# A change to a kernel

A Trainium2 kernel in raw Bass. Each change is traced through the code before it is run; then its result is given, and at the end why.

## The inputs

From the reference program:

~~~python
D_MODEL = 1024
BATCH = 1
SEQ = 256
DEPTH = 2
N_A_LAYERS = DEPTH // 2
N_B_LAYERS = DEPTH - N_A_LAYERS
D_FF = 2816
EPS = 1e-6
NEG = -1e30
M_HEADS = 8
M_DV = D_MODEL // M_HEADS
M_DQK = M_DV // 2
M_CHUNK = 64
N_QH = 16
N_KVH = 4
HEAD_DIM = 64
CMP_BLOCK = 32
CMP_STRIDE = 16
CMP_HIDDEN = 256
SEL_BLOCK = 64
SEL_TOPK = 16
WINDOW = 512
Q_BLOCK = 64
FORCE_SCORE = 1e4
N_MIXERS = 4
BLOCK_Q = 128
LN_EPS = 1e-5
RMS_EPS = 1e-6
DN_ALPHA = (2 * DEPTH) ** 0.25
DN_BETA = (8 * DEPTH) ** -0.25
ROPE_THETA = 500000.0
ROPE_FRACTION = 4
FOX_HEADS = 8
FOX_HEAD_DIM = D_MODEL // FOX_HEADS
DSA_HEADS = 8
DSA_HEAD_DIM = D_MODEL // DSA_HEADS
DSA_ROPE_DIM = DSA_HEAD_DIM // ROPE_FRACTION
DSA_NOPE_DIM = DSA_HEAD_DIM - DSA_ROPE_DIM
DSA_KV_RANK = 128
IDX_HEADS = 8
IDX_DIM = 64
IDX_ROPE_DIM = IDX_DIM // ROPE_FRACTION
TOPK_MAX = 256
RWKV_HEAD_DIM = 64
RWKV_HEADS = D_MODEL // RWKV_HEAD_DIM
RWKV_DECAY_LORA = 64
RWKV_AAA_LORA = 64
RWKV_GN_EPS = 64e-5
RET_HEADS = 4
def setup_inputs(seed=0):
    out = dict(first_inputs(seed))
    for name, value in second_inputs(seed + 1).items():
        if name != "x":
            out[name + "_2"] = value
    return out
def setup_inputs(seed=0):
    import zlib
    import numpy as np
    out = dict(_drawn_inputs(seed))
    spreads = {}
    factors = {'ffn_norm': 2.954,
     'a_g_head': 5.048,
     'kv_norm': 8.0,
     'cmp_pe': 8.0,
     'k_norm': 8.0,
     'b_q_norm': 8.0,
     'dsa_kv_norm_g_2': 8.0}
    for name, (base, spread) in spreads.items():
        noise = np.random.default_rng([zlib.crc32(name.encode()), seed]).standard_normal(out[name].shape)
        drawn = base * np.exp(spread * noise) if base else spread * noise
        out[name] = jnp.asarray(drawn.astype(out[name].dtype))
    for name, factor in factors.items():
        out[name] = (out[name] * factor).astype(out[name].dtype)
    return out
~~~

## The kernel

This version passes the check below. Parts that the changes do not touch are left out, as marked.

~~~python
from contextlib import ExitStack
import numpy as np
import concourse.bass as bass
from concourse import mybir
F32 = mybir.dt.float32
F32R = mybir.dt.float32r
U32 = mybir.dt.uint32
I32 = mybir.dt.int32
ALU = mybir.AluOpType
ACT = mybir.ActivationFunctionType
AX = mybir.AxisListType.X
P = 128
D = 1024
T = 256
KT = D // P
# ... lines 16 to 26 left out
HEADS = 8
# ... lines 28 to 67 left out
        return [(rows(w, 0, KT, c0, n), KT * n)]
    return [(rows(w, 4 * a, 4, c0, n), 4 * n) for a in range(2)]
def out_pieces(w):
    return [(rows(w, 2 * a, 2, 0, D), 2 * D) for a in range(4)]
def program(nc, a, out):
    A_CHUNK, B_CHUNK = "A", "B"
    stages = {
        "mlstm": (a["a_w_in"][0], [(A_CHUNK, 2048, 16), (A_CHUNK, 2064, 512), (A_CHUNK, 2576, 512),
# ... lines 76 to 84 stand in the diff
    order = ["ffn0", "mlstm", "mlstm_out", "ffn1", "kv", "ffn2", "nsa", "nsa_out", "ffn3",
             "fox", "fox_out", "dsa", "dsa_out"]
    outs = {"mlstm_out": a["a_w_out"][0], "nsa_out": a["b_w_out"][0], "fox_out": a["fox_w_out_2"],
            "dsa_out": a["dsa_w_out_2"]}
    first_piece, first_chunk, pieces = {}, {}, []
    n_chunks = 0
    for name in order:
        first_piece[name] = len(pieces)
        first_chunk[name] = n_chunks
# ... lines 94 to 97 left out
        else:
            w, chunks = stages[name]
# ... lines 100 to 103 left out
    with ExitStack() as ctx:
# ... lines 105 to 149 left out
        arena = sb("arena", [P, AW])
# ... lines 151 to 213 left out
        f_qT, f_kT, f_v, f_gate, d_sel = carve(0, 2048, 2048, 2048, 2048, 384)
        f_qT = f_qT.rearrange("p (k t) -> p k t", k=KT)
        f_kT = f_kT.rearrange("p (k t) -> p k t", k=KT)
        f_v = f_v.rearrange("p (s d) -> p s d", s=NT)
        f_gate = f_gate.rearrange("p (k t) -> p k t", k=KT)
        f_cm = xs[:, :, :].rearrange("p t d -> p (t d)").rearrange("p (h s) -> p h s", h=HEADS)
        z_mix = scr[:, :].rearrange("p (k t) -> p k t", k=KT)
        f_f = n_cm[:, 0:16].rearrange("p (t c) -> p t c", t=NT)
# ... lines 222 to 264 left out
        chunk_act = sem("chunk_act")
        chunk_dve = sem("chunk_dve")
# ... lines 267 to 285 left out
        pv_done = sem("pv_done")
        z_raw = sem("z_raw")
# ... lines 288 to 304 left out
        turns = ["ffn0", "mlstm", "mlstm_out", "ffn1", "kv", "ffn2", "nsa", "ffn3", "fox", "dsa"]
# ... lines 306 to 308 left out
        comes_from = {"mlstm": "ffn0", "ffn1": "mlstm_out", "kv": "ffn1", "ffn2": "ffn1", "nsa": "ffn2",
                      "ffn3": "nsa_out", "fox": "ffn3", "dsa": "ln0"}
        then_turns = {"ffn0": "mlstm", "mlstm_out": "ffn1", "ffn1": "kv", "ffn2": "nsa", "nsa_out": "ffn3",
                      "ffn3": "fox"}
        whole_banks = ("fox", "dsa")
# ... lines 314 to 338 left out
        unit0 = {"nsa": 0, "fox": 16, "dsa": 20}
        units = {"nsa": [(t, g, b) for t in range(NT) for g in range(KVH) for b in range(2)],
                 "fox": [(t, g, 0) for t in range(NT) for g in range(2)],
                 "dsa": [(t, g, 0) for t in range(NT) for g in range(2)]}
        unit_t = [t for st in ("nsa", "fox", "dsa") for t, _, _ in units[st]]
        zstage = {"nsa": 0, "fox": 1, "dsa": 2}
# ... lines 345 to 351 left out
        def chunk_end(stage, c):
            return first_piece[stage] + sum(2 if n * KT > PIECE else 1 for _, _, n in stages[stage][1][:c + 1])
        def piece_end(stage):
            later = [p for p in first_piece.values() if p > first_piece[stage]]
            return min(later) if later else NP
# ... lines 357 to 361 left out
        def cmp_piece(kv):
            return first_piece["ffn2"] + in_piece(2, cmp_after[kv]) + 2
        def out_of(f, i):
            return 3 * i + 4 + inserted(f, i + 2) if i < NI - 1 else 3 * i + 2 + inserted(f, NI)
        def turn_bank(name, t, w):
            if name == "mlstm_out":
                return 4 + 2 * t + w
            return w if t and name != "dsa" else 6 + w
        q_bank = (0, 1, 4, 5)
# ... lines 371 to 377 stand in the diff
            return P * j if i < 2 else place(j, T)
        def place(j, w):
            return 512 * (j % 2) + w * (j // 2)
        index_parts = [(0, (0, 2, 4, 6)), (0, (1, 3, 5, 7)), (1, (0, 2)), (1, (4, 6)), (1, (1, 3)), (1, (5, 7))]
        def second_tiles(u):
            return sum(unit_t[:u + 1])
        O_ps = PS[:, 6:8, :].rearrange("p b (k t) -> p (b k) t", t=P)
# ... lines 385 to 387 left out
        def _(sp):
# ... lines 389 to 392 left out
            for name in order:
                p0 = first_piece[name]
                if not name.startswith("ffn"):
                    for p in range(p0, piece_end(name)):
# ... lines 397 to 444 left out
        def _(pool):
# ... lines 446 to 471 left out
            for i, name in enumerate(["fox_out", "dsa_out"]):
# ... lines 473 to 481 left out
        def _(pe):
# ... lines 483 to 497 left out
            def turn_h(name, t, w):
                if name == "ffn2" and t:
                    pe.wait_ge(chunk_act, first_chunk["kv"] + 3)
                    pe.wait_ge(chunk_dve, first_chunk["kv"] + 3)
# ... lines 502 to 546 left out
            def ffn(f, during=None):
                name = f"ffn{f}"
                p0, n0 = first_piece[name], f * NI
# ... lines 550 to 612 left out
                in_half(NI - 1, 0)
                in_half(NI - 1, 1)
                out_step(NI - 2, lambda: turn_g(NI - 1))
                out_step(NI - 1)
            def chunk(stage, c, then=None):
                kind, _, n = stages[stage][1][c]
                q = first_chunk[stage] + c
# ... lines 620 to 626 stand in the diff
                ps = [(end - 1, 8)] if whole else [(end - 2, 4), (end - 1, 4)]
                pe.wait_ge(lo_done, end)
                if c == 0:
                    banks = []
                    for w in range(2):
                        wh, wl = parts_n(end - 1, 8, n) if whole else parts_n(end - 2 + w, 4, n)
                        k0 = 4 * w if whole else 0
# ... lines 634 to 647 left out
                tiles = range(NT) if kind == A_CHUNK else range(n // P)
                for m in tiles:
                    for i, (p, kn) in enumerate(ps):
                        wh, wl = parts_n(p, kn, n)
                        if kind == A_CHUNK:
# ... lines 653 to 671 left out
            def out_part(name, t, i):
                p = first_piece[name] + i
# ... lines 674 to 687 left out
            def out_stage(name, between=None):
                for t in range(NT):
                    if name != "mlstm_out":
                        pe.wait_ge(z_ready, 2 * zstage[name[:3]] + t + 1)
                    for i in range(4):
                        out_part(name, t, i)
                        if t == 0 and i == 1 and between:
                            between()
                        if t == 1 and i == 2 and name in then_turns:
                            for w in range(2):
                                turn_h(then_turns[name], 0, w)
# ... lines 699 to 706 left out
            def attend(stage, scores, values, finish=None):
                todo, u0 = units[stage], unit0[stage]
                def score(i):
                    t, g, b = todo[i]
                    u, w = u0 + i, P * (todo[i][0] + 1)
                    if i >= 2:
                        pe.wait_ge(masked, 4 * (u - 1))
                    bank = PS[:, 2 * (u % 2):2 * (u % 2) + 2, :].rearrange("p b n -> p (b n)")
                    for j in range(4):
                        last = scores(bank[:, place(j, w):place(j, w) + w], t, g, b, j, w)
                    last.then_inc(s_ready, 1)
                def turn_p(i):
                    u, t = u0 + i, todo[i][0]
                    pe.wait_ge(scaled, 4 * (u + 1))
                    if u:
                        pe.wait_ge(pt_act, u)
                    if second_tiles(u - 1) and u:
                        pe.wait_ge(pt_dve, second_tiles(u - 1))
                    for s in range(t + 1):
                        for j in range(4):
                            last = tr(PS[:, 4 + s, j * P:j * P + P], t_S[:, u % 2, j, s * P:s * P + P], ident)
                    last.then_inc(pt_ps, 1)
                def value(i):
                    u, (t, g, b) = u0 + i, todo[i]
                    pe.wait_ge(pt_act, u + 1)
                    if t:
                        pe.wait_ge(pt_dve, second_tiles(u))
                    if i and todo[i - 1][0] != t:
                        if finish:
                            finish(0)
                        pe.wait_ge(z_ready, 2 * zstage[stage] + 1)
                    values(t, g, b, t_PT[:, u % 2, :, :, :]).then_inc(pv_done, 1)
                score(0)
                for i in range(len(todo)):
                    if i + 1 < len(todo):
                        score(i + 1)
                    if i:
                        value(i - 1)
                    turn_p(i)
                value(len(todo) - 1)
            def attend_four(stage, scores, values, fill, uv=None):
                u0, name = unit0[stage], f"{stage}_out"
                def score(i):
                    t, g = i // 2, i % 2
                    w = P * (t + 1)
                    if t:
                        pe.wait_ge(masked, 4 * (u0 + 2))
                        pe.wait_ge(chunk_dve, first_chunk[stage] + len(stages[stage][1]))
# ... lines 755 to 770 left out
                def value(i):
# ... lines 772 to 775 left out
                    values(t, g, 0, t_PT[:, u % 2, :, :, :]).then_inc(pv_done, 1)
# ... lines 777 to 803 left out
            def per_head_values(V):
                def values(t, g, b, PT):
                    for j in range(4):
                        for s in range(t + 1):
                            last = mm(O_ps[:, 4 * g + j, :], V(s, 4 * g + j), PT[:, s, j, :],
                                      start=s == 0, stop=s == t, skip_group_check=True)
                    return last
                return values
# ... lines 812 to 822 left out
            pe.wait_ge(chunk_act, first_chunk["mlstm"] + 1)
            pe.wait_ge(chunk_dve, first_chunk["mlstm"] + 1)
# ... lines 825 to 835 left out
            chunk("mlstm", 4)
# ... lines 837 to 845 left out
            chunk("mlstm", 5)
            for j in range(2, 4):
                rows_of_heads(f"m_M{j}", grow[3], j)
            chunk("mlstm", 6)
# ... lines 850 to 866 left out
            pe.wait_ge(chunk_act, first_chunk["mlstm"] + 7)
            pe.wait_ge(chunk_dve, first_chunk["mlstm"] + 7)
# ... lines 869 to 877 left out
            out_stage("mlstm_out")
            ffn(1)
            chunk("kv", 0)
            chunk("kv", 1)
            chunk("kv", 2, "ffn2")
# ... lines 883 to 945 left out
            for c in range(3):
                chunk("nsa", c)
# ... lines 948 to 974 left out
            def n_values(t, g, b, PT):
                if b == 0:
                    for jj in range(2):
                        mm(O_ps[:, 2 * g + jj, :], VB[:, g, jj, :], n_cpT[:, t, g, :], start=jj == 0, stop=False,
                           skip_group_check=True)
                for s in range(t + 1):
                    for par_ in range(2):
                        last = mm(O_ps[64 * par_:64 * par_ + 64, 2 * g:2 * g + 2, :],
                                  VTS[:, b, s, HD * g:HD * g + HD], PT[:, s, par_:4:2, :], start=False,
                                  stop=b == 1 and s == t, skip_group_check=True)
                return last
# ... lines 986 to 1020 stand in the diff
                for c in range(3):
                    n, end = stages["dsa"][1][c][2], chunk_end("dsa", c)
                    if t == 0:
                        pe.wait_ge(lo_done, end)
                    for i in range(2):
                        if t == 0 and c == 2 and i == 1:
                            for w in range(2):
# ... lines 1028 to 1053 left out
            chunk("dsa", 3)
# ... lines 1055 to 1076 left out
            chunk("dsa", 4)
            pe.wait_ge(q_norm, 2)
            pe.wait_ge(chunk_act, first_chunk["dsa"] + 4)
            pe.wait_ge(chunk_dve, first_chunk["dsa"] + 4)
# ... lines 1081 to 1103 left out
            def uv(t):
                pe.wait_ge(ol_ready, t + 1)
                for hh in range(HEADS):
                    last = mm(O_ps[:, hh, :], d_wuv[:, hh, :], d_ol[:, hh, :], start=True, stop=True,
                              skip_group_check=True)
                last.then_inc(uv_done, 1)
            attend_four("dsa", d_scores, per_head_values(lambda s, hh: d_ckr[:, s, 0:P]), lambda: chunk("dsa", 5), uv)
        @block.scalar
        def _(act):
# ... lines 1113 to 1119 left out
            def hi(p, n=PIECE):
                act.wait_ge(landed[p % SLOTS], 32 * (p // SLOTS + 1))
                A(whi[:, p % SLOTS, 0:n], raw[:, p % SLOTS, 0:n], ACT.Copy).then_inc(hi_done, 1)
            def split_to(p_end):
                for p in range(split[0], min(p_end, NP)):
                    hi(p, pieces[p][1] if pieces[p] else PIECE)
                split[0] = max(split[0], min(p_end, NP))
# ... lines 1127 to 1132 left out
            def x_hi(name, t):
                for w in range(2):
                    act.wait_ge(turned, 4 * turns.index(name) + 2 * t + w + 1)
                    if name in gains:
                        for k in range(4):
                            last = A(XH[:, 4 * w + k, t * P:t * P + P], PS[:, turn_bank(name, t, w), k * P:k * P + P], ACT.Identity,
                                     scale=par[:, gains[name] + 4 * w + k:gains[name] + 4 * w + k + 1])
                    else:
                        last = A(XH[:, 4 * w:4 * w + 4, t * P:t * P + P],
                                 PS[:, turn_bank(name, t, w), :].rearrange("p (k t) -> p k t", k=4), ACT.Copy)
                    last.then_inc(turned_hi, 1)
            def turn(name, out=None):
                if out:
                    split_to(piece_end(out) + AHEAD - 1)
# ... lines 1147 to 1149 left out
                if out:
                    split_to(piece_end(out) + AHEAD)
# ... lines 1152 to 1156 left out
            def ffn(f, during=None):
                p0, n0 = first_piece[f"ffn{f}"], f * NI
                def exps(t, i):
# ... lines 1160 to 1163 left out
                    A(ffe[:, t, :], PS[:, 4 + t, 0:FC], ACT.Sigmoid, scale=rn[:, t:t + 1]).then_inc(exp_done, 1)
                def g_hi(i):
                    act.wait_ge(g_turned, n0 + i + 1)
                    to = GHz if i == NI - 1 else GH
                    A(to[:, :, :].rearrange("p k t -> p (k t)"), PS[:, 6, :], ACT.Copy).then_inc(gh_done, 1)
# ... lines 1169 to 1186 left out
            def even_bank(stage, c):
                split_to(min(chunk_end(stage, c) + AHEAD, first_piece["dsa_out"] + (4 if c == 5 else 1))
                         if stage == "dsa" else chunk_end(stage, c) + AHEAD)
                act.wait_ge(chunk_ps, first_chunk[stage] + c + 1)
                return bank_of(stage, c, 0)
# ... lines 1192 to 1194 left out
            def two(x):
                return x.rearrange("p (m t) -> p m t", m=2)
            def attend(stage, finish):
                todo, u0 = units[stage], unit0[stage]
                def exps(i):
                    u, w = u0 + i, P * (todo[i][0] + 1)
                    for j in range(4):
                        c = 4 * u + j
                        act.wait_ge(masked, c + 1)
                        A(t_S[:, u % 2, j, 0:w], t_S[:, u % 2, j, 0:w], ACT.Exp, scale=-1.0, bias=nmin[:, c:c + 1],
                          accum_out=zsum[:, c:c + 1]).then_inc(expd, 1)
                exps(0)
                for i in range(len(todo)):
                    if i + 1 < len(todo):
                        exps(i + 1)
                    act.wait_ge(pt_ps, u0 + i + 1)
                    A(t_PT[:, (u0 + i) % 2, 0, :, :].rearrange("p j t -> p (j t)"), PS[:, 4, :], ACT.Copy)\
                        .then_inc(pt_act, 1)
                    if i and todo[i - 1][0] != todo[i][0]:
                        finish(0, u0 + i)
                finish(1, u0 + len(todo))
            def exps_four(stage, i):
                u, w = unit0[stage] + i, P * (i // 2 + 1)
                for j in range(4):
                    c = 4 * u + j
                    act.wait_ge(masked, c + 1)
                    A(t_S[:, u % 2, j, 0:w], t_S[:, u % 2, j, 0:w], ACT.Exp, scale=-1.0, bias=nmin[:, c:c + 1],
                      accum_out=zsum[:, c:c + 1]).then_inc(expd, 1)
            def first_of_pt(stage, i):
                u = unit0[stage] + i
                act.wait_ge(pt_ps, u + 1)
                A(t_PT[:, u % 2, 0, :, :].rearrange("p j t -> p (j t)"), PS[:, 4 + i if i < 2 else 4, :], ACT.Copy)\
                    .then_inc(pt_act, 1)
            def z_parts(stage):
                def finish(t, _):
                    act.wait_ge(z_raw, 2 * (zstage[stage] - 1) + t + 1)
                    A(XH[:, :, t * P:t * P + P], z_mix, ACT.Copy).then_inc(z_hi, 1)
                return finish
# ... lines 1233 to 1239 left out
            split_to(1)
            x_hi("ffn0", 1)
            split_to(2)
# ... lines 1243 to 1249 left out
            o = even_bank("mlstm", 0)
            A(m_g[:, 0, :], o[:, 0:16], ACT.Identity, scale=rn[:, 0:1]).then_inc(chunk_act, 1)
            for c in (1, 2):
                o = even_bank("mlstm", c)
                A(m_og[:, 0, 512 * (c - 1):512 * c], o, ACT.Identity, scale=rn[:, 0:1]).then_inc(chunk_act, 1)
# ... lines 1255 to 1257 left out
            def log_forget(n):
                act.wait_ge(for_act, for_act_no[f"abs{n}"])
                A(grow[2], grow[2], ACT.Sigmoid, scale=-1.0).then_inc(by_act, 1)
            log_forget(0)
            act.wait_ge(chunk_act, first_chunk["mlstm"] + 3)
            act.wait_ge(chunk_dve, first_chunk["mlstm"] + 3)
            A(m_og, m_og, ACT.Sigmoid).then_inc(by_act, 1)
            o = even_bank("mlstm", 3)
            A(m_v[:, 0, 0:4, 0:P], o.rearrange("p (h d) -> p h d", h=4), ACT.Identity, scale=r2[:, 0:1]).then_inc(chunk_act, 1)
            o = side("m_floor")
            A(m_floor, o[:, 0:16].rearrange("p (t h) -> p t h", t=NT), ACT.Exp, scale=-1.0).then_inc(side_act, 1)
            o = even_bank("mlstm", 4)
            A(m_v[:, 0, 4:8, 0:P], o.rearrange("p (h d) -> p h d", h=4), ACT.Identity, scale=r2[:, 0:1]).then_inc(chunk_act, 1)
            def decay(j):
                o = side(f"m_M{j}")
                act.wait_ge(side_dve, looks(side_no["m_a"], "dve"))
                for i in range(2):
                    hh = 2 * j + i
                    A(m_E[:, hh, 0:T], o[:, i * T:i * T + T], ACT.Sigmoid, scale=-1.0, bias=m_a[:, 0, hh:hh + 1])
                    last = A(m_E[:, hh, T:384], o[:, i * T + P:i * T + T], ACT.Sigmoid, scale=-1.0,
# ... lines 1278 to 1281 left out
            o = even_bank("mlstm", 5)
            A(m_qT[:, 0:2, :], two(o), ACT.Copy).then_inc(chunk_act, 1)
            decay(2)
            decay(3)
            o = even_bank("mlstm", 6)
            A(m_kT[:, 0:2, :], two(o), ACT.Copy).then_inc(chunk_act, 1)
# ... lines 1288 to 1301 left out
            o = even_bank("kv", 0)
            A(v_cd[:, 0, :, :, :], dup8(o), ACT.Identity, scale=rn[:, 0:1]).then_inc(chunk_act, 1)
            def kv_halves(c):
                o = even_bank("kv", c)
                A(v_k[:, c - 1, 0, :, :], o[:, 0:256].rearrange("p (h d) -> p h d", h=KVH), ACT.Identity, scale=rn[:, 0:1])
                A(VTS[:, c - 1, 0, :], o[:, 256:512], ACT.Identity, scale=rn[:, 0:1]).then_inc(chunk_act, 1)
            def shifted(name, c):
                o = side(name)
                A(v_ct[0:64, 2 * c:2 * c + 2, :], two(o)[0:64, :, :], ACT.Copy)
                A(v_ct[64:128, 2 * c:2 * c + 2, 0:T - 1], two(o)[64:128, :, 1:T], ACT.Copy).then_inc(side_act, 1)
# ... lines 1312 to 1314 left out
            def block_hi(kv):
# ... lines 1316 to 1320 left out
                A(FH[:, :, :, 0:NCMP], v_fs, ACT.Copy).then_inc(by_act, 1)
# ... lines 1322 to 1324 left out
            def compressing(i, t):
# ... lines 1326 to 1329 left out
                elif t == 0 and i in (2, 3):
                    c = 2 * (i - 2)
                    o, b = side(f"kt{c}"), i - 2
                    A(KTS[:, b, 0:2, :], two(o), ACT.Identity, scale=par[:, R_KN + 1 + b:R_KN + 2 + b]).then_inc(side_act, 1)
# ... lines 1334 to 1337 left out
                elif (i, t) == (5, 1):
                    o = side("c0T")
                    A(v_scT[:, :, :].rearrange("p k m -> p (k m)"), o[:, 0:256], ACT.Copy).then_inc(side_act, 1)
# ... lines 1341 to 1344 left out
                elif (i, t) == (8, 1):
                    o = side("c1T")
                    for k in range(2):
                        src = o[:, k * P:k * P + P].rearrange("p (g n) -> p g n", g=KVH)
                        last = A(v_rep[:, k, :, :, :], src.unsqueeze(2).to_broadcast([P, KVH, 4, 32]), ACT.Copy)
# ... lines 1350 to 1353 left out
            for c in (0, 1):
                o = even_bank("nsa", c)
                A(xs[:, 0, 512 * c:512 * c + 512], o, ACT.Identity, scale=rn[:, 0:1]).then_inc(chunk_act, 1)
            o = even_bank("nsa", 2)
            A(n_gt[:, 0, :], o[:, 0:48], ACT.Identity, scale=rn[:, 0:1]).then_inc(chunk_act, 1)
            act.wait_ge(chunk_act, first_chunk["nsa"] + 3)
            act.wait_ge(chunk_dve, first_chunk["nsa"] + 3)
            A(n_gt, n_gt, ACT.Sigmoid).then_inc(by_act, 1)
            for j in (0, 2):
                act.wait_ge(q_ps, j + 1)
                A(n_qT[:, 2 * j:2 * j + 2, :], two(PS[:, 4 + j, :]), ACT.Identity, scale=qgain[:, 0:1])\
                    .then_inc(qT_act, 1)
            act.wait_ge(cs_neg, 1)
            A(n_cs, n_cs, ACT.Exp, scale=-1.0).then_inc(cs_exp, 1)
            act.wait_ge(cs_ps, 3)
            A(n_cpT[:, 0, :, :].rearrange("p g q -> p (g q)"), PS[:, 4, :], ACT.Copy).then_inc(cs_exp, 1)
            def n_finish(t, u):
                act.wait_ge(pv_done, u)
                A(XH[:, :, t * P:t * P + P], O_ps, ACT.Copy).then_inc(z_hi, 1)
            attend("nsa", n_finish)
            turn("ffn3", "nsa_out")
# ... lines 1375 to 1402 stand in the diff
                    .then_inc(by_act, 1)
            first = first_piece["dsa"]
            split_to(first + 3)
            deviation("ln0", 0)
            x_hi("dsa", 0)
            split_to(first + 5)
            deviation("ln0", 1)
            split_to(first + 7)
            x_hi("dsa", 1)
            act.wait_ge(chunk_ps, first_chunk["dsa"] + 1)
            A(d_ckr[:, 0, 0:160], PS[:, dsa_bank(0, 0), 0:160], ACT.Copy)
            A(d_qi[:, 0, 0:212], PS[:, dsa_bank(0, 0), 160:372], ACT.Copy).then_inc(chunk_act, 1)
            act.wait_ge(chunk_ps, first_chunk["dsa"] + 2)
            A(d_qi[:, 0, 212:512], PS[:, dsa_bank(1, 0), 0:300], ACT.Copy)
            A(d_kiwi[:, 0, 0:72], PS[:, dsa_bank(1, 0), 300:372], ACT.Copy).then_inc(chunk_act, 1)
            act.wait_ge(chunk_ps, first_chunk["dsa"] + 3)
            A(xs[:, 0, 0:512], PS[:, dsa_bank(2, 0), :], ACT.Copy).then_inc(chunk_act, 1)
            split_to(first + 8)
            o = side("wuk0")
            A(d_wukT[:, 0:4, :].rearrange("p h c -> p (h c)"), o, ACT.Copy).then_inc(side_act, 1)
            split_to(first + 9)
            o = side("qi0")
            A(d_qiT[:, 0:2, :], two(o), ACT.Copy).then_inc(side_act, 1)
            o = even_bank("dsa", 3)
            A(xs[:, 0, 512:1024], o, ACT.Copy).then_inc(chunk_act, 1)
            o = side("ki_ckv")
            A(d_kiT, o[:, 0:T], ACT.Copy)
            A(d_ckvT, o[:, T:2 * T], ACT.Identity, scale=par[:, R_CKV:R_CKV + 1]).then_inc(side_act, 1)
            def index_relu(i):
# ... lines 1432 to 1434 left out
                A(S_idx[:, i % 2, :], o, ACT.Relu, scale=0.125).then_inc(side_act, 1)
            for i in range(4):
                index_relu(i)
            split_to(first + 13)
            silu_sigmoid("dsa", 4, 0)
            for j in (0, 2):
                act.wait_ge(q_ps, 4 + j + 1)
                A(d_qT[:, 2 * j:2 * j + 2, :], two(PS[:, q_bank[j], :]), ACT.Copy, scale=-float(P) ** -0.5)\
# ... lines 1443 to 1445 left out
            for j in (0, 2):
                o = side(f"ql{j}")
                A(d_ql[:, 2 * j:2 * j + 2, :], two(o), ACT.Copy).then_inc(side_act, 1)
            exps_four("dsa", 0)
            exps_four("dsa", 1)
            silu_sigmoid("dsa", 5, 4)
            first_of_pt("dsa", 0)
            first_of_pt("dsa", 1)
            dsa_parts = z_parts("dsa")
            def latent_out(t):
                act.wait_ge(pv_done, unit0["dsa"] + 2 * t + 2)
                A(d_ol, O_ps, ACT.Identity, scale=par[:, R_CKV:R_CKV + 1]).then_inc(ol_ready, 1)
            latent_out(0)
            exps_four("dsa", 2)
            dsa_parts(0, 0)
            exps_four("dsa", 3)
            first_of_pt("dsa", 2)
            first_of_pt("dsa", 3)
# ... lines 1464 to 1468 left out
        def _(dve):
# ... lines 1470 to 1480 left out
            def split_to(p_end):
                for p in range(split[0], min(p_end, NP)):
                    lo(p, pieces[p][1] if pieces[p] else PIECE)
                split[0] = max(split[0], min(p_end, NP))
            def root(name, w, to=rr):
# ... lines 1486 to 1489 left out
                link(V.tensor_scalar(y.bitcast(I32), y.bitcast(I32), -1.0, float(0x5F3759DF), ALU.mult, ALU.add))
# ... lines 1491 to 1521 left out
            def two(x):
                return x.rearrange("p (m t) -> p m t", m=2)
            def sums_done(stage, name, t, w):
                if t == 1 and w == 1:
                    dve.wait_ge(used, piece_end(stage))
                else:
                    dve.wait_ge(acc_done, 3 * updates[name] + 2 * t + w + 1)
            def update(name, scale, t, w):
                sums_done(name, name, t, w)
                part = h[:, t, 512 * w:512 * w + 512]
                V.scalar_tensor_tensor(out=part, in0=acc_ps[:, t, w, :], scalar=scale, in1=part,
                                       op0=ALU.mult, op1=ALU.add).then_inc(h_part, 1)
            def update_and_turn(name, scale):
                then = then_turns[name]
                for t in range(NT):
                    for w in range(2):
                        update(name, scale, t, w)
# ... lines 1539 to 1548 left out
            def ffn(f, during=None):
                p0, n0 = first_piece[f"ffn{f}"], f * NI
# ... lines 1551 to 1587 left out
            def odd_bank(stage, c):
                split_to(chunk_end(stage, c) + AHEAD)
                dve.wait_ge(used, chunk_end(stage, c))
                return bank_of(stage, c, 1)
# ... lines 1592 to 1594 left out
            def attend(stage, masks, finish, gate=None):
                todo, u0 = units[stage], unit0[stage]
                def mask(i):
                    (t, g, b), u = todo[i], u0 + i
                    w = P * (t + 1)
                    dve.wait_ge(s_ready, u + 1)
                    if u >= 2:
                        dve.wait_ge(pt_ps, u - 1)
                    bank = PS[:, 2 * (u % 2):2 * (u % 2) + 2, :].rearrange("p b n -> p (b n)")
                    for j in range(4):
                        V.tensor_tensor_reduce(t_S[:, u % 2, j, 0:w], bank[:, place(j, w):place(j, w) + w], masks(t, g, j), 1.0, BIG * 4,
                                               ALU.add, ALU.min, nmin[:, 4 * u + j:4 * u + j + 1]).then_inc(masked, 1)
                def scale(i):
                    (t, g, b), u = todo[i], u0 + i
                    w = P * (t + 1)
                    r = rz[:, 4 * u:4 * u + 4]
                    dve.wait_ge(expd, 4 * u + 4)
                    link(V.reciprocal(r, zsum[:, 4 * u:4 * u + 4]))
                    if gate:
                        link(V.tensor_tensor(r, r, gate(t, g, b), ALU.mult))
                    for j in range(4):
                        V.tensor_scalar(t_S[:, u % 2, j, 0:w], t_S[:, u % 2, j, 0:w], rz[:, 4 * u + j:4 * u + j + 1],
                                        None, ALU.mult).then_inc(scaled, 1)
                mask(0)
                for i in range(len(todo)):
                    if i + 1 < len(todo):
                        mask(i + 1)
                    scale(i)
                    if todo[i][0]:
                        dve.wait_ge(pt_ps, u0 + i + 1)
                        V.tensor_copy(t_PT[:, (u0 + i) % 2, 1, :, :].rearrange("p j t -> p (j t)"), PS[:, 5, :])\
                            .then_inc(pt_dve, 1)
                    if i and todo[i - 1][0] != todo[i][0]:
                        finish(0, u0 + i)
                finish(1, u0 + len(todo))
            def mask_four(stage, i, mask):
                u, w = unit0[stage] + i, P * (i // 2 + 1)
                dve.wait_ge(s_ready, u + 1)
                dve.wait_ge(pt_ps, u - 1)
                for j in range(4):
                    at = score_at(i, j)
                    V.tensor_tensor_reduce(t_S[:, u % 2, j, 0:w], score_bank(i)[:, at:at + w], mask(i // 2, i % 2, j),
                                           1.0, BIG * 4, ALU.add, ALU.min, nmin[:, 4 * u + j:4 * u + j + 1])\
                        .then_inc(masked, 1)
            def scale_four(stage, i):
                u, w = unit0[stage] + i, P * (i // 2 + 1)
                dve.wait_ge(expd, 4 * u + 4)
                link(V.reciprocal(rz[:, 4 * u:4 * u + 4], zsum[:, 4 * u:4 * u + 4]))
                for j in range(4):
                    V.tensor_scalar(t_S[:, u % 2, j, 0:w], t_S[:, u % 2, j, 0:w], rz[:, 4 * u + j:4 * u + j + 1],
                                    None, ALU.mult).then_inc(scaled, 1)
            def second_of_pt(stage, i):
                u = unit0[stage] + i
                dve.wait_ge(pt_ps, u + 1)
                V.tensor_copy(t_PT[:, u % 2, 1, :, :].rearrange("p j t -> p (j t)"), PS[:, 5, :]).then_inc(pt_dve, 1)
            def low_of_z(stage, t, z):
                dve.wait_ge(z_hi, 2 * zstage[stage] + t + 1)
                V.tensor_tensor(XL[:, :, t * P:t * P + P], z, XH[:, :, t * P:t * P + P].bitcast(F32), ALU.subtract)\
                    .then_inc(z_ready, 1)
# ... lines 1654 to 1696 left out
            V.tensor_scalar(m_g[:, 1, :], o[:, 0:16], rn[:, 1:2], None, ALU.mult).then_inc(chunk_dve, 1)
            for c in (1, 2):
                o = odd_bank("mlstm", c)
                V.tensor_scalar(m_og[:, 1, 512 * (c - 1):512 * c], o, rn[:, 1:2], None, ALU.mult).then_inc(chunk_dve, 1)
# ... lines 1701 to 1729 left out
            V.tensor_scalar(m_v[:, 1, 0:4, 0:P], o.rearrange("p (h d) -> p h d", h=4), r2[:, 1:2], None, ALU.mult).then_inc(chunk_dve, 1)
# ... lines 1731 to 1733 left out
            V.tensor_scalar(m_v[:, 1, 4:8, 0:P], o.rearrange("p (h d) -> p h d", h=4), r2[:, 1:2], None, ALU.mult).then_inc(chunk_dve, 1)
# ... lines 1735 to 1745 left out
            V.tensor_copy(m_qT[:, 2:4, :], two(o)).then_inc(chunk_dve, 1)
            decay(2)
            o = odd_bank("mlstm", 6)
            V.tensor_copy(m_kT[:, 2:4, :], two(o)).then_inc(chunk_dve, 1)
# ... lines 1750 to 1791 left out
            V.tensor_scalar(v_cd[:, 1, :, :, :], dup8(o), rn[:, 1:2], None, ALU.mult).then_inc(chunk_dve, 1)
            def kv_halves(c):
                o = odd_bank("kv", c)
                V.tensor_scalar(v_k[:, c - 1, 1, :, :], o[:, 0:256].rearrange("p (h d) -> p h d", h=KVH), rn[:, 1:2], None, ALU.mult)
                V.tensor_scalar(VTS[:, c - 1, 1, :], o[:, 256:512], rn[:, 1:2], None, ALU.mult).then_inc(chunk_dve, 1)
            def shifted(name, c):
                o = side(name)
                V.tensor_copy(v_ct[0:64, 2 * c:2 * c + 2, :], two(o)[0:64, :, :])
                V.tensor_copy(v_ct[64:128, 2 * c:2 * c + 2, 0:T - 1], two(o)[64:128, :, 1:T]).then_inc(side_dve, 1)
            kv_halves(1)
            split_to(chunk_end("kv", 2) + AHEAD)
# ... lines 1803 to 1840 left out
            def key_half(c):
                o, b = side(f"kt{c}"), c // 2
                V.tensor_scalar(KTS[:, b, 2:4, :], two(o), par[:, R_KN + 1 + b:R_KN + 2 + b], None, ALU.mult)\
                    .then_inc(side_dve, 1)
            def compressing(i, t):
                if (i, t) == (0, 0):
                    dve.wait_ge(chunk_dve, first_chunk["kv"] + 3)
                    dve.wait_ge(chunk_act, first_chunk["kv"] + 3)
# ... lines 1849 to 1901 left out
            for c in (0, 1):
                o = odd_bank("nsa", c)
                V.tensor_scalar(xs[:, 1, 512 * c:512 * c + 512], o, rn[:, 1:2], None, ALU.mult).then_inc(chunk_dve, 1)
            dve.wait_ge(chunk_act, first_chunk["nsa"] + 2)
            dve.wait_ge(chunk_dve, first_chunk["nsa"] + 2)
# ... lines 1907 to 1910 left out
            o = odd_bank("nsa", 2)
            V.tensor_scalar(n_gt[:, 1, :], o[:, 0:48], rn[:, 1:2], None, ALU.mult).then_inc(chunk_dve, 1)
# ... lines 1913 to 1917 left out
            for j in (1, 3):
                dve.wait_ge(q_ps, j + 1)
                V.tensor_scalar(n_qT[:, 2 * j:2 * j + 2, :], two(PS[:, 4 + j, :]), qgain[:, 0:1], None, ALU.mult)\
# ... lines 1921 to 1942 left out
            dve.wait_ge(cs_ps, 4)
            V.tensor_copy(n_cpT[:, 1, :, :].rearrange("p g q -> p (g q)"), PS[:, 5, :]).then_inc(cs_neg, 1)
            def n_finish(t, u):
                low_of_z("nsa", t, O_ps)
            attend("nsa", lambda t, g, j: caus[:, P * (1 - t):2 * P], n_finish,
                   lambda t, g, b: n_gt[:, t, QH * (b + 1) + 4 * g:QH * (b + 1) + 4 * g + 4])
            split_to(piece_end("nsa_out") + AHEAD - 1)
# ... lines 1950 to 1956 stand in the diff
                dve.wait_ge(chunk_act, first_chunk[stage] + c + 1)
                g = f_gate[:, m:m + 4, :]
# ... lines 1959 to 1994 stand in the diff
            for w in range(2):
                x_lo("dsa", 0, w)
            split_to(first + 5)
            layer_norm("fox", 0, 1)
            split_to(first + 6)
            for w in range(2):
                x_lo("dsa", 1, w)
            split_to(first + 7)
            dve.wait_ge(used, chunk_end("dsa", 0))
            V.tensor_copy(d_ckr[:, 1, 0:160], PS[:, dsa_bank(0, 1), 0:160])
            V.tensor_copy(d_qi[:, 1, 0:212], PS[:, dsa_bank(0, 1), 160:372]).then_inc(chunk_dve, 1)
            dve.wait_ge(used, chunk_end("dsa", 1))
            V.tensor_copy(d_qi[:, 1, 212:512], PS[:, dsa_bank(1, 1), 0:300])
            V.tensor_copy(d_kiwi[:, 1, 0:72], PS[:, dsa_bank(1, 1), 300:372]).then_inc(chunk_dve, 1)
            o = side("wuk1")
            V.tensor_copy(d_wukT[:, 4:8, :].rearrange("p h c -> p (h c)"), o).then_inc(side_dve, 1)
            dve.wait_ge(chunk_act, first_chunk["dsa"] + 2)
            dve.wait_ge(chunk_dve, first_chunk["dsa"] + 2)
# ... lines 2013 to 2032 left out
            split_to(first + 8)
            dve.wait_ge(used, chunk_end("dsa", 2))
            V.tensor_copy(xs[:, 1, 0:512], PS[:, dsa_bank(2, 1), :]).then_inc(chunk_dve, 1)
            o = side("qi1")
            V.tensor_copy(d_qiT[:, 2:4, :], two(o)).then_inc(side_dve, 1)
# ... lines 2038 to 2051 left out
            split_to(first + 10)
            dve.wait_ge(used, chunk_end("dsa", 3))
            V.tensor_copy(xs[:, 1, 512:1024], bank_of("dsa", 3, 1)).then_inc(chunk_dve, 1)
# ... lines 2055 to 2082 left out
            dve.wait_ge(chunk_act, first_chunk["dsa"] + 4)
            dve.wait_ge(chunk_dve, first_chunk["dsa"] + 4)
# ... lines 2085 to 2090 left out
            split_to(first + 11)
            for j in (1, 3):
                dve.wait_ge(q_ps, 4 + j + 1)
                V.tensor_scalar(d_qT[:, 2 * j:2 * j + 2, :], two(PS[:, q_bank[j], :]), -float(P) ** -0.5, None, ALU.mult)\
# ... lines 2095 to 2097 left out
            for j in (1, 3):
                o = side(f"ql{j}")
                V.tensor_copy(d_ql[:, 2 * j:2 * j + 2, :], two(o)).then_inc(side_dve, 1)
            silu_gate("dsa", 4, 0)
            def d_mask(t, g, j):
                return d_sel[:, 0:P] if t == 0 else d_sel[:, P:384]
            mask_four("dsa", 0, d_mask)
            mask_four("dsa", 1, d_mask)
            split_to(first + 12)
            scale_four("dsa", 0)
            scale_four("dsa", 1)
            choose(1)
# ... lines 2110 to 2117 stand in the diff
            mask_four("dsa", 3, d_mask)
            low_of_z("dsa", 0, z_mix)
            scale_four("dsa", 2)
            scale_four("dsa", 3)
            split_to(first + 15)
            second_of_pt("dsa", 2)
            second_of_pt("dsa", 3)
            split_to(NP)
            dve.wait_ge(uv_done, 2)
            raw_z("dsa", 1)
            low_of_z("dsa", 1, z_mix)
            for t in range(NT):
                layer_norm("dsa", 1, t)
_INS = ["x", "ffn_norm", "ffn_w_in", "ffn_w_out", "mix_norm", "a_w_in", "a_b_if", "a_g_head", "a_w_out", "kv_norm",
        "kv_w", "cmp_pe", "cmp_w1", "cmp_w2", "k_norm", "b_w_in", "b_q_norm", "b_w_out", "ln_g_2", "ln_b_2",
        "fox_w_in_2", "fox_b_f_2", "fox_w_out_2", "dsa_w_in_2", "dsa_kv_norm_g_2", "dsa_w_uk_2", "dsa_w_uv_2",
# ... lines 2134 to 2151 left out
~~~

## The check

Each version is built for the chip and then run in the instruction-level simulator with its race detector on. The run must end, and the outputs must be finite and agree with the reference within bounds. A version can fail by a data race, a semaphore race, a deadlock, NaN or inf, wrong values, a read of memory that it has not written, or a refusal by the build. The simulator fills memory that was never written with NaN and refuses most reads of bytes that still belong to an earlier tile. The race detector takes semaphore waits and drains, with what follows from them, as order. Queue order serves between TensorE's matmuls and transposes, except in the row-tile case below; on another engine it does not order a compute instruction's write after an earlier compute instruction's read, whatever the distance. It also counts as data races, when nothing orders them, two engines on one PSUM bank and 32-partition quadrant, reads included; two matmuls from different row tiles of one tiling mode into one bank and quadrant; and two Pool instructions in which different Q7 cores both read or both write the same 16 partitions, the cores being counted from each operand's start partition. A wait on an engine's compute instruction covers its earlier compute instructions. Most reads of SBUF or PSUM bytes last written under another tensor's name are refused, padding included.

## Change 1, to the kernel above

~~~diff
--- before.py
+++ after.py
@@ -76,9 +76,9 @@
                                    (A_CHUNK, 1024, 512), (A_CHUNK, 1536, 512), (B_CHUNK, 0, 512), (B_CHUNK, 512, 512)]),
         "kv": (a["kv_w"], [(A_CHUNK, 0, 512), (A_CHUNK, 512, 512), (A_CHUNK, 1024, 512)]),
         "nsa": (a["b_w_in"][0], [(A_CHUNK, 0, 512), (A_CHUNK, 512, 512), (A_CHUNK, 1024, 48)]),
-        "fox": (a["fox_w_in_2"], [(A_CHUNK, 3072, 8), (B_CHUNK, 3080, 512), (B_CHUNK, 3592, 512),
-                                  (A_CHUNK, 2048, 512), (A_CHUNK, 2560, 512), (B_CHUNK, 0, 512), (B_CHUNK, 512, 512),
-                                  (B_CHUNK, 1024, 512), (B_CHUNK, 1536, 512)]),
+        "fox": (a["fox_w_in_2"], [(A_CHUNK, 2736, 344), (A_CHUNK, 2048, 344), (A_CHUNK, 2392, 344), (B_CHUNK, 3080, 512),
+                                  (B_CHUNK, 0, 512), (B_CHUNK, 512, 512), (B_CHUNK, 1024, 512), (B_CHUNK, 1536, 512),
+                                  (B_CHUNK, 3592, 512)]),
         "dsa": (a["dsa_w_in_2"], [(A_CHUNK, 1024, 372), (A_CHUNK, 1396, 372), (A_CHUNK, 0, 512),
                                   (A_CHUNK, 512, 512), (B_CHUNK, 1768, 512), (B_CHUNK, 2280, 512)]),
     }
@@ -371,7 +371,7 @@
         def dsa_bank(c, t):
             return (4, 5, 0)[c] if t == 0 else c + 1
         def chunk_bank(stage, c):
-            return 2 if (stage, c) == ("dsa", 5) else 4 - 2 * (c % 3)
+            return 2 if (stage, c) in (("fox", 8), ("dsa", 5)) else 4 - 2 * (c % 3)
         def score_bank(i):
             return PS[:, i, :] if i < 2 else PS[:, 2 * i - 4:2 * i - 2, :].rearrange("p b n -> p (b n)")
         def score_at(i, j):
@@ -620,7 +620,10 @@
                 b0 = chunk_bank(stage, c)
                 end = chunk_end(stage, c)
                 if c >= 3:
-                    evicted = q - (5, 5, 5, 1, 1, 0)[c] if stage == "dsa" else q - 2
+                    if (stage, c) == ("fox", 8):
+                        pe.wait_ge(chunk_act, q)
+                        pe.wait_ge(chunk_dve, q)
+                    evicted = q - (1 if c < 5 else 0) if stage == "dsa" else q - 2
                     pe.wait_ge(chunk_act, evicted)
                     pe.wait_ge(chunk_dve, evicted)
                 whole = n * KT <= PIECE
@@ -986,35 +989,34 @@
             attend("nsa", n_scores, n_values)
             out_stage("nsa_out")
             ffn(3)
-            for c in range(3):
-                chunk("fox", c)
+            chunk("fox", 0)
+            chunk("fox", 1)
             pe.wait_ge(chunk_act, first_chunk["fox"] + 1)
             pe.wait_ge(chunk_dve, first_chunk["fox"] + 1)
             o = side("f_rows")
             for t in range(NT):
                 last = tr(o[0:HEADS, t * P:t * P + P], f_f[:, t, :], ident)
             last.then_inc(side_ps, 1)
+            chunk("fox", 2)
             chunk("fox", 3)
-            chunk("fox", 4)
             pe.wait_ge(side_src, src_no["f_cum"])
             rows_of_heads("f_C0", grow[3], 0)
             rows_of_heads("f_C1", grow[3], 1)
-            chunk("fox", 5)
+            chunk("fox", 4)
             rows_of_heads("f_C2", grow[3], 2)
             rows_of_heads("f_C3", grow[3], 3)
-            for c in range(6, 9):
+            for c in range(5, 8):
                 chunk("fox", c)
-            pe.wait_ge(chunk_act, first_chunk["fox"] + 9)
-            pe.wait_ge(chunk_dve, first_chunk["fox"] + 9)
+            pe.wait_ge(chunk_act, first_chunk["fox"] + 8)
+            pe.wait_ge(chunk_dve, first_chunk["fox"] + 8)
             def f_scores(o, t, g, b, j, w):
                 last = mm(o, f_qT[:, 4 * g + j, t * P:t * P + P], f_kT[:, 4 * g + j, 0:w], start=True, stop=t == 1,
                           skip_group_check=True)
                 if t == 0:
                     last = mm(o, ident, caus[:, P:2 * P], start=False, stop=True, skip_group_check=True)
                 return last
-            attend("fox", f_scores,
-                   per_head_values(lambda s, hh: f_v[:, s, hh * P:hh * P + P]))
-            out_stage("fox_out")
+            attend_four("fox", f_scores, per_head_values(lambda s, hh: f_v[:, s, hh * P:hh * P + P]),
+                        lambda: chunk("fox", 8))
             for w in range(2):
                 turn_h("dsa", 0, w)
             for t in range(NT):
@@ -1375,28 +1377,41 @@
             ffn(3)
             turn("fox")
             o = even_bank("fox", 0)
-            A(f_f[:, 0, :], o[:, 0:8], ACT.Copy).then_inc(chunk_act, 1)
+            A(f_f[:, 0, :], o[:, 336:344], ACT.Copy)
+            A(f_v[:, 0, 688:1024], o[:, 0:336], ACT.Copy).then_inc(chunk_act, 1)
+            o = even_bank("fox", 1)
+            A(f_v[:, 0, 0:344], o[:, 0:344], ACT.Copy).then_inc(chunk_act, 1)
             def silu_sigmoid(stage, c, m):
                 o = even_bank(stage, c)
                 A(f_gate[:, m:m + 2, :], two(o), ACT.Sigmoid)
                 act.wait_ge(used, chunk_end(stage, c))
                 A(f_gate[:, m + 2:m + 4, :], two(bank_of(stage, c, 1)), ACT.Sigmoid).then_inc(chunk_act, 1)
-            silu_sigmoid("fox", 1, 0)
-            silu_sigmoid("fox", 2, 4)
             o = side("f_rows")
             A(grow[1], o[0:HEADS, 0:T], ACT.Identity, bias=bif[:, 2:3]).then_inc(side_act, 1)
             log_forget(1)
-            for c in (3, 4):
+            o = even_bank("fox", 2)
+            A(f_v[:, 0, 344:688], o[:, 0:344], ACT.Copy).then_inc(chunk_act, 1)
+            silu_sigmoid("fox", 3, 0)
+            for c in (4, 5):
                 o = even_bank("fox", c)
-                A(f_v[:, 0, 512 * (c - 3):512 * (c - 3) + 512], o, ACT.Copy).then_inc(chunk_act, 1)
-            for c in (5, 6):
+                A(f_qT[:, 4 * (c - 4):4 * (c - 4) + 2, :], two(o), ACT.Copy, scale=-float(P) ** -0.5)\
+                    .then_inc(chunk_act, 1)
+            for c in (6, 7):
                 o = even_bank("fox", c)
-                A(f_qT[:, 4 * (c - 5):4 * (c - 5) + 2, :], two(o), ACT.Copy, scale=-float(P) ** -0.5)\
-                    .then_inc(chunk_act, 1)
-            for c in (7, 8):
-                o = even_bank("fox", c)
-                A(f_kT[:, 4 * (c - 7):4 * (c - 7) + 2, :], two(o), ACT.Copy).then_inc(chunk_act, 1)
-            attend("fox", z_parts("fox"))
+                A(f_kT[:, 4 * (c - 6):4 * (c - 6) + 2, :], two(o), ACT.Copy).then_inc(chunk_act, 1)
+            split_to(first_piece["fox_out"] + 3)
+            exps_four("fox", 0)
+            exps_four("fox", 1)
+            silu_sigmoid("fox", 8, 4)
+            first_of_pt("fox", 0)
+            first_of_pt("fox", 1)
+            fox_parts = z_parts("fox")
+            fox_parts(0, 0)
+            exps_four("fox", 2)
+            exps_four("fox", 3)
+            first_of_pt("fox", 2)
+            first_of_pt("fox", 3)
+            fox_parts(1, 0)
             def deviation(name, t):
                 act.wait_ge(for_act, for_act_no[f"{name}{t}"])
                 A(scr[:, :], h[:, t, :], ACT.Square, bias=lns[:, 4 + t:5 + t], accum_out=ss[:, t:t + 1])\
@@ -1950,7 +1965,10 @@
             update_and_turn("nsa_out", 1.0)
             ffn(3)
             o = odd_bank("fox", 0)
-            V.tensor_copy(f_f[:, 1, :], o[:, 0:8]).then_inc(chunk_dve, 1)
+            V.tensor_copy(f_f[:, 1, :], o[:, 336:344])
+            V.tensor_copy(f_v[:, 1, 688:1024], o[:, 0:336]).then_inc(chunk_dve, 1)
+            o = odd_bank("fox", 1)
+            V.tensor_copy(f_v[:, 1, 0:344], o[:, 0:344]).then_inc(chunk_dve, 1)
             def silu_gate(stage, c, m):
                 if stage == "fox":
                     split_to(chunk_end(stage, c) + AHEAD)
@@ -1959,36 +1977,49 @@
                 b0 = chunk_bank(stage, c)
                 V.tensor_tensor(g, g, PS[:, b0:b0 + 2, :].rearrange("p b (m t) -> p (b m) t", m=2), ALU.mult)\
                     .then_inc(chunk_dve, 1)
-            silu_gate("fox", 1, 0)
-            silu_gate("fox", 2, 4)
             log_forget(1, "f_rows")
             V.tensor_copy(grow[3], grow[2]).then_inc(side_src, 1)
-            for c in (3, 4):
-                o = odd_bank("fox", c)
-                V.tensor_copy(f_v[:, 1, 512 * (c - 3):512 * (c - 3) + 512], o).then_inc(chunk_dve, 1)
+            o = odd_bank("fox", 2)
+            V.tensor_copy(f_v[:, 1, 344:688], o[:, 0:344]).then_inc(chunk_dve, 1)
+            silu_gate("fox", 3, 0)
             def gate_sums(j):
                 o = two(side(f"f_C{j}"))
                 V.tensor_tensor(f_cm[:, 2 * j:2 * j + 2, :], o, caus.unsqueeze(1).to_broadcast([P, 2, T]), ALU.add)\
                     .then_inc(side_dve, 1)
             gate_sums(0)
             gate_sums(1)
-            for c in (5, 6):
+            for c in (4, 5):
                 o = odd_bank("fox", c)
-                V.tensor_scalar(f_qT[:, 4 * (c - 5) + 2:4 * (c - 5) + 4, :], two(o), -float(P) ** -0.5, None, ALU.mult)\
+                V.tensor_scalar(f_qT[:, 4 * (c - 4) + 2:4 * (c - 4) + 4, :], two(o), -float(P) ** -0.5, None, ALU.mult)\
                     .then_inc(chunk_dve, 1)
-                if c == 5:
+                if c == 4:
                     gate_sums(2)
                     gate_sums(3)
-            for c in (7, 8):
+            for c in (6, 7):
                 o = odd_bank("fox", c)
-                V.tensor_copy(f_kT[:, 4 * (c - 7) + 2:4 * (c - 7) + 4, :], two(o)).then_inc(chunk_dve, 1)
-            def gated_z(stage, t):
+                V.tensor_copy(f_kT[:, 4 * (c - 6) + 2:4 * (c - 6) + 4, :], two(o)).then_inc(chunk_dve, 1)
+            split_to(first_piece["fox_out"] + 3)
+            def raw_z(stage, t):
                 V.tensor_tensor(z_mix, O_ps, f_gate[:, :, t * P:t * P + P], ALU.mult).then_inc(z_raw, 1)
-                low_of_z(stage, t, z_mix)
-            def f_finish(t, u):
-                dve.wait_ge(pv_done, u)
-                gated_z("fox", t)
-            attend("fox", lambda t, g, j: f_cm[:, 4 * g + j, 0:P * (t + 1)], f_finish)
+            def f_mask(t, g, j):
+                return f_cm[:, 4 * g + j, 0:P * (t + 1)]
+            mask_four("fox", 0, f_mask)
+            mask_four("fox", 1, f_mask)
+            scale_four("fox", 0)
+            scale_four("fox", 1)
+            silu_gate("fox", 8, 4)
+            dve.wait_ge(pv_done, unit0["fox"] + 2)
+            raw_z("fox", 0)
+            mask_four("fox", 2, f_mask)
+            low_of_z("fox", 0, z_mix)
+            mask_four("fox", 3, f_mask)
+            scale_four("fox", 2)
+            scale_four("fox", 3)
+            second_of_pt("fox", 2)
+            second_of_pt("fox", 3)
+            dve.wait_ge(pv_done, unit0["fox"] + 4)
+            raw_z("fox", 1)
+            low_of_z("fox", 1, z_mix)
             first = first_piece["dsa"]
             split_to(first + 3)
             layer_norm("fox", 0, 0)
@@ -2110,8 +2141,6 @@
             silu_gate("dsa", 5, 4)
             split_to(first + 13)
             mask_four("dsa", 2, d_mask)
-            def raw_z(stage, t):
-                V.tensor_tensor(z_mix, O_ps, f_gate[:, :, t * P:t * P + P], ALU.mult).then_inc(z_raw, 1)
             dve.wait_ge(uv_done, 1)
             raw_z("dsa", 0)
             split_to(first + 14)
~~~

### Trace

1. Hunks in order.
 - Fox chunk table: nine chunks, now 344, 344, 344 (A), then 512 x 6 (B).
 - `chunk_bank`: fox chunk 8 moves to banks 2, 3.
 - PE `chunk`: fox chunk 8 gets two extra waits; the dsa eviction tuple is rewritten.
 - PE fox stage: new order; `attend_four` replaces `attend` plus `out_stage`.
 - ACT fox stage: new evictions, `exps_four`, `first_of_pt`, `fox_parts`.
 - DVE fox stage: the same, with `raw_z`, `mask_four`, `scale_four`, `second_of_pt`.
 - DVE dsa: the definition of `raw_z` moves earlier.

2. Columns. Chunk 0 is 2736..3079. Its first 336 columns are v columns 688..1023, and 336:344 are columns 3072..3079, the old 8-wide f chunk. Chunk 1 gives v 0:344 and chunk 2 gives v 344:688. ACT and DVE write exactly these slices for t=0 and t=1, so all 1024 columns of `f_v` are covered. Gate columns 3080 go to m=0 (chunk 3) and 3592 to m=4 (chunk 8). Chunks 4, 5 are q and 6, 7 are k, with offsets `c - 4` and `c - 6`.

3. Pieces. `PIECE` is not printed. 344*8 = 2752 makes either one piece or two of 1376; `chunk_end`, `whole` and `pieces[p][1]` all follow n, and dsa already has 372-wide chunks. A first chunk has either form in `chunk`'s `c == 0` branch.

4. The dsa tuple. The old values at c=3, 4, 5 are 1, 1, 0; the new expression gives 1, 1, 0. Equal.

5. Banks of fox chunks 0..8: 4, 2, 0, 4, 2, 0, 4, 2, then 2 (each with its neighbour). Chunk 3 waits for q-2 = first+1, so chunk 0 has left banks 4, 5. Chunk 8 follows chunk 7 in the same banks: would q-2 be too weak? Yes, alone, but the added waits ask for `chunk_act` and `chunk_dve` at q = first+8, which includes chunk 7.

6. Increment counts. ACT increments in chunk order 0, 1, 2, 3, 4..7, 8, one each; DVE likewise. For chunk 0 the `f_f` copy has no increment, but the following `f_v` copy on the same queue has it, and a wait covers earlier instructions. PE's wait at first+1 therefore covers `f_f`.

7. Cycle around f_rows? PE does chunks 0, 1, then f_rows, needing only first+1. ACT does fox 0, fox 1, then waits for f_rows; DVE does fox 0, fox 1, then `log_forget`, which needs ACT's part. No side needs chunk 2 before f_rows. After chunk 3, PE wants `f_cum`; DVE signals it before chunk 2. DVE then takes chunk 2, gate 3, `gate_sums(0)`, `(1)`, chunk 4, `(2)`, `(3)`; PE issues f_C0, f_C1, chunk 4, f_C2, f_C3. The orders match.

8. Scores. Units 16 and 17 use banks 0 and 1, formerly chunk 5; PE has waited for first+8. Four heads of 128 fill one bank. Does a later head's `start=True` spoil an earlier head? The Trainium skill's PSUM page says it clears bits, not data, over the bank; head j's mask matmul comes before head j+1's start, so each finished sum stays.

9. Units 18, 19 use banks 0-1 and 2-3. `score` for t=1 waits for masked 4*(u0+2) = 72 and `chunk_dve` first+9. The second comes from `silu_gate("fox", 8, 4)`, which itself waits for `chunk_act` +9. Banks 2, 3 are free by then, and banks 0, 1 are read out by the first two masks.

10. t_S reuse. `mask_four` for i=2 waits pt_ps >= 17, the transpose of unit 16; i=3 waits 18. At i=0, 1 the values 15 and 16 are nsa's. ACT's `exps_four` waits masked, DVE's scale waits expd 4u+4.

11. XH and XL are chunk 8's operand and are overwritten by z. ACT's `fox_parts(0, 0)` comes after `silu_sigmoid("fox", 8, 4)`, which waits `used`; DVE's `low_of_z` comes after `silu_gate`. The overwrite is behind the reads.

12. O_ps and z_mix for t=1. The middle of `attend_four` is left out. Could value(2) overwrite banks 6, 7 before `raw_z("fox", 0)` reads them? Unit 18's P^T needs its scaled scores, and DVE issues `mask_four("fox", 2)` and `scale_four` after `raw_z`; `second_of_pt` also follows. A wait on those covers the read. For z_mix, `raw_z("fox", 1)` follows a wait on pv_done 20, which depends on `second_of_pt`, issued after `low_of_z("fox", 0, z_mix)`; ACT's read is covered by the z_hi wait.

13. Cycle in the attention? ACT: exps 0, 1, silu 8, PT 0, 1, then z_raw. DVE: masks, scales, gate 8, pv_done 18, `raw_z`, mask 2. Values 0, 1 need only PT 0, 1. For dsa, DVE also waits `uv_done` 1 before mask 3, so the shared routine has values 0, 1 ahead of turning unit 2. Counts: z_raw reaches 1, 2 in fox, matching 2*(1-1)+t+1; dsa takes 3, 4. z_hi waits are 3, 4.

14. Splits. Both engines split to `fox_out`+3 before exps and masks, five pieces past chunk 7. If slots are short, these wait for chunk 8 to be consumed; its pieces are split first, and its waits at first+8 are met before. Where `fill` stands in `attend_four` is not printed. At dsa, ACT needs chunk 5 before it copies PT. The fourth out piece comes with `chunk_end + AHEAD`; the dsa cap of `dsa_out`+1 at c=4 only bites for AHEAD above 3, which would include it. `AHEAD` itself is unseen.

15. `uv=None` is used by fox; the parameter exists with that default, but its branch is unseen. `out_stage` is removed, and `name = f"{stage}_out"` in `attend_four`, with dsa having no `out_stage` call, shows the output product inside it.

16. Names. `raw_z` is defined before both uses; `gated_z` and `f_finish` have no remaining printed use. `first`, `f_mask` and `fox_parts` are local.

17. Weighing. No printed line yields a fault. The riskiest access is chunk 8 in banks 2, 3 between chunk 7 and unit 19, closed by `pe.wait_ge(chunk_act, q)`, its DVE twin and the `chunk_dve` wait in `score`. The remaining doubt is a hang over slots or the unseen part of `attend_four`. A pass is forecast.

Verdict before the run: it passes the check (chance of passing: 80 in 100).

### Result

The version failed with a data race.

~~~text
RaceCondition: Single-core race (core 0)
READ(arena) without proper synchronization with prior op WRITE(arena) which is DVE instruction #1170, but this READ is only synchronized with DVE instructions through #1168.
Prior Instruction I-11433 : DVE TensorTensor wait:S[chunk_act]>=22 out=[dt.float32@arena_set+7168:[[12672, 128], [1, 1024]]] in=[dt.float32@arena_set+7168:[[12672, 128], [1, 1024]], dt.float32@PS_set+1024:[[4096, 128], [1, 1024]]] op=AluOpType.mult  update:S[chunk_dve]++1
Current Instruction I-11435 : DVE TensorTensor wait:S[pv_done]>=18 out=[dt.float32@scr_set:[[1024, 128], [1, 1024]]] in=[dt.float32@PS_set+3072:[[4096, 128], [1, 1024]], dt.float32@arena_set+6144:[[12672, 128], [256, 8], [1, 128]]] op=AluOpType.mult  update:S[z_raw]++1
~~~

## Trying a fix

The prior instruction is `silu_gate("fox", 8, 4)`: it waits for `chunk_act` 22, which is `first_chunk["fox"]` 13 plus 9, and writes 1024 columns of `f_gate` at 7168. The current one is `raw_z("fox", 0)`, which reads all eight gate heads from 6144. Both run on DVE, and queue order alone is not accepted. Its wait for `pv_done` 18 rests on units 16 and 17, whose last DVE inputs are scales issued before the gate. The change moved gate chunk 8 to this place. In dsa, `mask_four("dsa", 2)` stands before `raw_z`; its `s_ready` wait follows PE's wait for the last `chunk_dve`. Fox masks unit 18 only afterwards. The repair must order the read after `chunk_dve` 22; a direct wait does so without moving any work. `raw_z("fox", 1)` lies behind the same wait.

~~~diff
--- before.py
+++ after.py
@@ -2009,4 +2009,5 @@
             scale_four("fox", 1)
             silu_gate("fox", 8, 4)
+            dve.wait_ge(chunk_dve, first_chunk["fox"] + 9)
             dve.wait_ge(pv_done, unit0["fox"] + 2)
             raw_z("fox", 0)
~~~

The gate product makes the ninth fox increment of `chunk_dve`, so the new wait is met by an instruction already issued on the same queue; it adds no cycle and changes no count. It covers that write and every earlier gate write before `raw_z`. The remaining risk is a second fault behind this one, likely in the unprinted middle of `attend_four` or in the split order. The printed bank, z and t_S dependencies recount correctly, so a pass is more likely. Chance of passing: 80 in 100.

The patched version passed the check.

The pass confirms that ordering `raw_z("fox", 0)` after the ninth fox chunk closes the race and that no further fault shows in the simulator; the patched version was not run on a chip. The patch cures the fault and keeps the whole change. Placing `mask_four("fox", 2, f_mask)` before `raw_z`, as dsa does, is another place to mend, untested.

## Why change 1 failed

The deciding rule, from the Trainium skill's VectorE page and the check, is that DVE queue order does not make a read after a write safe. In the passing kernel both gate chunks preceded PE's `chunk_dve` wait at `first_chunk["fox"] + 9`, so `pv_done` covered them. In the changed version the value and turning steps of `attend_four` stand partly in left-out lines; that `pv_done` 18 does not cover the gate multiply is shown by the message, whose order stops at DVE #1168, before #1170.

Whether a chip errs here is unclear: the stale region measured there is about the last 32 bf16 columns, while `raw_z("fox", 0)` skips the final 128 written columns (t=1 of head 7).

The trace in hindsight. Step 13 recited "gate 8, pv_done 18, `raw_z`" and tested it only for a cycle. No step asked what orders `raw_z`'s read of `f_gate` after the multiply on the same queue. Step 12 examined `raw_z` only for overwrites of `O_ps` and `z_mix`, not for its second input.

The evidence was already collected: step 6 has the gate as the ninth `chunk_dve` increment, step 8 uses PE's wait at first+8, step 9 places the wait for first+9 in t=1 scores, and step 13 says values 0 and 1 need only the transposed tiles. Nothing among these ties `pv_done` 18 to DVE's gate multiply of chunk 8. Comparing the order of `mask_four` for unit 2 and `raw_z` in fox and dsa would have shown the difference.

The slot doubt of step 14 was not settled by the failing run; the patched version ran to its end with the same splits, so they do not hang. Step 17's "No printed line yields a fault" is false: the printed `silu_gate("fox", 8, 4)` and `raw_z("fox", 0)` are the racing pair.

To carry over. When a producer is moved past a cross-engine wait that used to cover it, recheck every later read of its output, those on the same VectorE queue included: find a semaphore wait or a drain that implies the write itself has completed.
